# A change to a kernel

A Trainium2 kernel in Tile for eight cores. Each change is traced through the code before it is run; then its result is given, and at the end why.

## The inputs

From the reference program:

~~~python
D_MODEL = 1024
BATCH = 1
SEQ = 1024
DEPTH = 2
N_META = 16
D_CONV = 512
CONV_A_WIDTH = 3
DN_HEADS = 4
DN_HEAD_DIM = 128
DN_DIM = DN_HEADS * DN_HEAD_DIM
DN_CONV_WIDTH = 4
DN_CHUNK = 64
D_MIX = D_CONV + DN_DIM
IN_DIM = 3 * D_CONV + 4 * DN_DIM + 2 * DN_HEADS
SWA_HEADS = 16
SWA_KV_HEADS = 4
SWA_HEAD_DIM = 64
SWA_WINDOW = 128
SWA_BLOCK = 128
D_FF = 2816
FFN_CONV_WIDTH = 3
EPS = 1e-6
N_EVEN = (DEPTH + 1) // 2
N_ODD = DEPTH // 2
kernel_name = "hybrid_shortconv_gdn_swa_convffn_meta"
_drawn_inputs = setup_float32
def setup_float32(seed: int = 0) -> dict:
    key = jax.random.key(0)
    ks = jax.random.split(key, 24)
    nrm = lambda k, s, scale: jax.random.normal(k, s, jnp.float32) * scale
    gain = lambda k, s: 1.0 + 0.05 * jax.random.normal(k, s, jnp.float32)
    dt = jnp.exp(jax.random.uniform(ks[7], (N_EVEN, DN_HEADS), jnp.float32, np.log(1e-3), np.log(1e-1)))
    return {
        "x": nrm(ks[0], (BATCH, SEQ, D_MODEL), 1.0),
        "meta_tokens": nrm(ks[1], (N_META, D_MODEL), 1.0),
        "attn_norm_w": gain(ks[2], (DEPTH, D_MODEL)),
        "ffn_norm_w": gain(ks[3], (DEPTH, D_MODEL)),
        "mix_w_in": nrm(ks[4], (N_EVEN, D_MODEL, IN_DIM), D_MODEL ** -0.5),
        "conv_a_w": nrm(ks[5], (N_EVEN, CONV_A_WIDTH, D_CONV), CONV_A_WIDTH ** -0.5),
        "dn_conv_w": nrm(ks[6], (N_EVEN, DN_CONV_WIDTH, 3 * DN_DIM), DN_CONV_WIDTH ** -0.5),
        "dn_a_log": jnp.log(jax.random.uniform(ks[8], (N_EVEN, DN_HEADS), jnp.float32, 1.0, 16.0)),
        "dn_dt_bias": dt + jnp.log(-jnp.expm1(-dt)),
        "dn_norm_w": gain(ks[9], (N_EVEN, DN_HEAD_DIM)),
        "mix_w_out": nrm(ks[10], (N_EVEN, D_MIX, D_MODEL), D_MIX ** -0.5),
        "swa_wq": nrm(ks[11], (N_ODD, D_MODEL, SWA_HEADS * SWA_HEAD_DIM), D_MODEL ** -0.5),
        "swa_wk": nrm(ks[12], (N_ODD, D_MODEL, SWA_KV_HEADS * SWA_HEAD_DIM), D_MODEL ** -0.5),
        "swa_wv": nrm(ks[13], (N_ODD, D_MODEL, SWA_KV_HEADS * SWA_HEAD_DIM), D_MODEL ** -0.5),
        "swa_q_norm_w": gain(ks[14], (N_ODD, SWA_HEAD_DIM)),
        "swa_k_norm_w": gain(ks[15], (N_ODD, SWA_HEAD_DIM)),
        "swa_sinks": nrm(ks[16], (N_ODD, SWA_HEADS), 0.5),
        "swa_wo": nrm(ks[17], (N_ODD, SWA_HEADS * SWA_HEAD_DIM, D_MODEL), (SWA_HEADS * SWA_HEAD_DIM) ** -0.5),
        "ffn_w_up": nrm(ks[18], (DEPTH, D_MODEL, 2 * D_FF), D_MODEL ** -0.5),
        "ffn_conv_w": nrm(ks[19], (DEPTH, FFN_CONV_WIDTH, D_FF), FFN_CONV_WIDTH ** -0.5),
        "ffn_w_down": nrm(ks[20], (DEPTH, D_FF, D_MODEL), D_FF ** -0.5),
    }
def setup_float32(seed=0):
    import zlib
    import numpy as np
    out = dict(_drawn_inputs(seed))
    spreads = {}
    factors = {'swa_q_norm_w': 8.0, 'swa_k_norm_w': 8.0, 'swa_sinks': 8.0}
    for name, (base, spread) in spreads.items():
        noise = np.random.default_rng([zlib.crc32(name.encode()), seed]).standard_normal(out[name].shape)
        drawn = base * np.exp(spread * noise) if base else spread * noise
        out[name] = __import__('jax').numpy.asarray(drawn.astype(out[name].dtype))
    for name, factor in factors.items():
        out[name] = (out[name] * factor).astype(out[name].dtype)
    return out
def setup_inputs():
    return {k: jnp.asarray(v).astype(jnp.bfloat16) for k, v in setup_float32(0).items()}
~~~

## The kernel

This version passes the check below. Parts that the changes do not touch are left out, as marked.

~~~python
import numpy as np
import ml_dtypes
from concourse import mybir, bass
from concourse.libnrt import PhysicalAddress, get_dma_mask_from_physical, logical_to_physical_core_id
from concourse.kernels.custom_comms.operand import DstId, remote_transfer
BF = mybir.dt.bfloat16
F16 = mybir.dt.float16
F32 = mybir.dt.float32
AF = mybir.ActivationFunctionType
OP = mybir.AluOpType
GROUPS = [list(range(8))]
EPS = 1e-6
T = 520
C = 104
NCH = 5
HALO0 = 10
W0 = T + HALO0
HF = 8
EXT = 144
KW = 247
CAXES = ("core_b", "hbm")
NEG = -1e30
def input_shard_spec():
    return {
        "conv_a_w": (None, None, CAXES),
# ... lines 26 to 35 left out
    }
def _tables():
    bf = ml_dtypes.bfloat16
    ident = np.eye(128, dtype=bf)
# ... lines 40 to 68 left out
    sm = np.zeros((8, 128, 2), dtype=np.float32)
    sm[4:, :, 0] = 1.0
    sm[:4, :, 1] = 1.0
    return consts, triu, am, sm.reshape(8 * 128, 2)
def _send(tc, cc, sem, plan):
    for arm in tc.SwitchCoreId([mybir.EngineType.Pool], n=512):
        base = arm.logical - arm.logical % 8
        me = arm.logical % 8
        taken = 0
        trs = []
        todo = plan(me)
        order = sorted(range(len(todo)), key=lambda q: (todo[q][0] // 4 == me // 4))
        for q in order:
            dr, ne, src, dst = todo[q]
            pd = logical_to_physical_core_id((base + dr) % 128, arm.node_id_4 & 1, trn_type="TRN2")
            free = get_dma_mask_from_physical(arm.pa.phys, pd) & ~taken
            es = [e for e in range(16) if free >> e & 1][:ne]
            assert len(es) == ne, (me, dr, hex(free))
            m = sum(1 << e for e in es)
            taken |= m
            pa = PhysicalAddress.from_phys(pd)
            trs.append(remote_transfer(dst_ids=[DstId(rid=pa.rid, pnc=pa.pnc)], dma_engine_mask=m,
                                       remote_sem=sem.sem, src=src, dst=dst))
        if trs:
            cc.remote_dma_fused(trs)
def kernel(tc, ins, outs):
    nc = tc.nc
    consts_np, triu_np, am_np, sm_np = _tables()
    d_const = nc.inline_tensor(consts_np, name="k_const")
    d_triu = nc.inline_tensor(triu_np.reshape(128, -1), name="k_triu")
# ... lines 99 to 101 left out
    cc_ = pid % 4
    ss_ = pid // 4
    with tc.sbuf_pool(name="sb", bufs=1) as sb, tc.psum_pool(name="pp", bufs=1) as pp:
        stack = [sb]
        opened = {}
        def push(name):
            cm_ = tc.sbuf_pool(name=name, bufs=1, reuse_waits="tile")
            opened[name] = cm_
            stack.append(cm_.__enter__())
        def pop(name):
            stack.pop()
            opened[name].__exit__(None, None, None)
        def st(name, shape, dt=F16, **kw):
            return stack[-1].tile(shape, dt, name=name, **kw)
        def P2(name="p2"):
            return pp.tile([128, 2, 512], F32, name=name, tag="p2", bufs=3)
        def P1(name="p1", dt=F32):
            return pp.tile([128, 512 if dt == F32 else 1024], dt, name=name, tag="p1", bufs=2)
# ... lines 120 to 135 left out
        res = st("res", [128, 2, T], F32)
        id16 = st("id16", [128, 128])
        con = st("con", [128, 3 * 128 + 9 * C], BF)
        tri = st("tri", [128, 2, C], F32)
        sm = st("sm", [128, 2], F32)
        NR = 70
        pr = st("pr", [NR, 128], BF)
        prm = st("prm", [128, NR], F32)
        gsc = st("gsc", [C, 2], BF)
        snk = st("snk", [C, 4], BF)
        wout = st("wout", [128, 4, 2, 256], BF)
        wup = [st("wup0", [128, 8, 2, 704], BF), None]
        wdn = [st("wdn0", [128, 6, 4, 256], BF), None]
        onesF = st("onesF", [4, 128], F32)
        nc.gpsimd.memset(onesF[:], 1.0)
        eps4 = st("eps4", [128, 1], F32)
        nc.gpsimd.memset(eps4[:], 4 * EPS)
        push("pA0")
        hnT = st("hnT", [128, 8, W0])
        win = st("win", [128, 8, 7, 128], BF)
        wba = st("wba", [128, 8, 2], BF)
        dgc = st("dgc", [128, 15, 128], BF)
        xr = st("xr", [106, 5, 256], BF)
        push("pA1")
        x = ins["x"][0]
        meta = ins["meta_tokens"]
        dma = nc.sync.dma_start
        xt = st("xt", [106, 5, 1024], BF)
        fA = st("fA", [26, 1024], BF)
        fB = st("fB", [26, 1024], BF)
        nc.vector.memset(fA[:], 0.0)
        dma(out=xt[:, 1:5, :], in_=x[bass.ds(ss_ * 520 + 80, 424), :].rearrange("(t p) d -> p t d", p=106))
        dma(out=fA[10:26, :], in_=meta[:, :])
        dma(out=fB[:], in_=x[494:520, :])
        dma(out=xt[26:106, 0, :], in_=x[bass.ds(ss_ * 520, 80), :])
        dma(out=sm[:], in_=d_sm[bass.ds(pid * 128, 128), :])
        dma(out=con[:], in_=d_const[:, :])
        ident = con[:, 0:128]
        blk = con[:, 128:256]
        ones = con[:, 256:384]
        cm = con[:, 384:].rearrange("p (n c) -> p n c", n=9)
        dma(out=tri[:].rearrange("p a b -> p (a b)"), in_=d_triu[:, :])
        nc.gpsimd.memset(pr[:], 0.0)
        dma(out=pr[0:8, :], in_=ins["attn_norm_w"][0].rearrange("(k p) -> k p", p=128))
        dma(out=pr[8:10, :], in_=ins["ffn_norm_w"][0, bass.ds(cc_ * 256, 256)].rearrange("(k p) -> k p", p=128))
        dma(out=pr[10:12, :], in_=ins["attn_norm_w"][1, bass.ds(cc_ * 256, 256)].rearrange("(k p) -> k p", p=128))
        dma(out=pr[12:14, :], in_=ins["ffn_norm_w"][1, bass.ds(cc_ * 256, 256)].rearrange("(k p) -> k p", p=128))
        dma(out=pr[14:17, :], in_=ins["conv_a_w"][0])
        for g in range(3):
            dma(out=pr[17 + 4 * g:21 + 4 * g, :], in_=ins["dn_conv_w"][0][:, bass.ds(cc_ * 128 + 512 * g, 128)])
        dma(out=pr[29:30, :], in_=ins["dn_norm_w"][:, :])
        dma(out=pr[30:31, 0:64], in_=ins["swa_q_norm_w"][:, :])
        dma(out=pr[30:31, 64:128], in_=ins["swa_q_norm_w"][:, :])
        dma(out=pr[31:32, 0:64], in_=ins["swa_k_norm_w"][:, :])
        dma(out=pr[31:32, 64:128], in_=ins["swa_k_norm_w"][:, :])
        for l in range(2):
            for tp in range(3):
                r0 = 32 + 18 * l + 6 * tp
                dma(out=pr[r0:r0 + 5, :], in_=ins["ffn_conv_w"][l, tp, 0:640].rearrange("(k p) -> k p", p=128))
                dma(out=pr[r0 + 5:r0 + 6, 0:64], in_=ins["ffn_conv_w"][l, tp:tp + 1, 640:704])
        dma(out=gsc[:, 0:1], in_=ins["dn_a_log"][0:1, :].broadcast_to([C, 1]))
        dma(out=gsc[:, 1:2], in_=ins["dn_dt_bias"][0:1, :].broadcast_to([C, 1]))
        dma(out=snk[:], in_=ins["swa_sinks"][0:1, :].broadcast_to([C, 4]))
        wi = ins["mix_w_in"][0]
        wiv = wi[:, 0:3584].rearrange("(k p) (g f) -> p k g f", p=128, g=7)
        for g in (4, 3, 5, 0, 2, 1, 6):
            dma(out=win[:, :, g, :], in_=wiv[:, :, g, bass.ds(cc_ * 128, 128)])
        wbv = wi[:, 3584:3592].rearrange("(k p) (g f) -> p k g f", p=128, g=2)
        dma(out=wba[:, :, 0:1], in_=wbv[:, :, 0, bass.ds(cc_, 1)])
        dma(out=wba[:, :, 1:2], in_=wbv[:, :, 1, bass.ds(cc_, 1)])
        wov = ins["mix_w_out"][0].rearrange("(i c p) d -> p c i d", p=128, i=2)
        for i in range(2):
            dma(out=wout[:, :, i, :], in_=wov[:, :, i, :])
        def load_ffn(l):
            v = ins["ffn_w_up"][l].rearrange("(k p) (g f) -> p k g f", p=128, g=2)
            for k in range(8):
                dma(out=wup[l][:, k], in_=v[:, k, :, bass.ds(cc_ * 704, 704)])
            for q in range(4):
                col = ((pid + (1 + q)) % 4) * 256
                dma(out=wdn[l][:, 0:5, q, :],
                    in_=ins["ffn_w_down"][l, 0:640, bass.ds(col, 256)].rearrange("(k p) d -> p k d", p=128))
                dma(out=wdn[l][0:64, 5, q, :], in_=ins["ffn_w_down"][l, 640:704, bass.ds(col, 256)])
        load_ffn(0)
        with tc.collective(
            replica_groups=GROUPS,
            shared_outs=[rS[:], rBig[:], rR1[:]] + [t[:] for t in hx[:2] + hq + he + heq],
            sems=12,
        ) as cc:
            sems = list(cc.sems)
            def ag(src, dst_of, n_eng=4):
                return lambda r: [(4 * (r // 4) + j, n_eng, src, dst_of(r % 4)) for j in range(4)]
            V, A, PE, G = nc.vector, nc.scalar, nc.tensor, nc.gpsimd
            def rsq(o, i, **kw):
                A.activation(o, i, AF.Ln, **kw)
                A.activation(o, o, AF.Exp, scale=-0.5)
            V.tensor_scalar(out=fB[:], in0=fB[:], scalar1=sm[0:26, 0:1], scalar2=None, op0=OP.mult)
            V.scalar_tensor_tensor(out=xt[0:26, 0, :], in0=fA[:], scalar=sm[0:26, 1:2], in1=fB[:], op0=OP.mult, op1=OP.add)
            V.tensor_copy(id16[:], ident)
            ptp = P1("ptp", BF)
            PE.transpose(ptp[:, 0:NR], pr[:], ident[0:NR, 0:NR])
            V.tensor_copy(prm[:], ptp[:, 0:NR])
            V.tensor_scalar(out=prm[:, 30:31], in0=prm[:, 30:31], scalar1=0.125, scalar2=None, op0=OP.mult)
            ssq0 = st("ssq0", [106, 5], F32)
            junk = st("junk", [128, 1024])
            junk2 = st("junk2", [128, 1024])
            for t in (1, 2, 3, 4, 0):
                if t in (1, 3, 0):
                    A.activation(junk[0:106, :], xt[:, t, :], AF.Square, accum_out=ssq0[:, t:t + 1])
                else:
                    V.scalar_tensor_tensor(out=junk2[0:106, :], in0=xt[:, t, :], scalar=1.0, in1=xt[:, t, :],
                                           op0=OP.mult, op1=OP.mult, accum_out=ssq0[:, t:t + 1])
            rs0 = st("rs0", [106, 5], F32)
            V.tensor_scalar(out=rs0[:], in0=ssq0[:], scalar1=1.0 / 1024, scalar2=EPS, op0=OP.mult, op1=OP.add)
            rsq(rs0[:], rs0[:])
            xn = st("xn", [106, 5, 1024])
            for t in range(5):
                V.tensor_scalar(out=xn[:, t, :], in0=xt[:, t, :], scalar1=rs0[:, t:t + 1], scalar2=None, op0=OP.mult)
            for k in range(8):
                p = P1("pt", F16)
                for t in range(5):
                    PE.transpose(p[:, 106 * t:106 * t + 106], xn[:, t, 128 * k:128 * k + 128], id16[0:106, 0:106])
                if k % 2:
                    V.tensor_scalar(out=hnT[:, k, :], in0=p[:, 0:W0], scalar1=prm[:, k:k + 1], scalar2=None, op0=OP.mult)
                else:
                    A.activation(hnT[:, k, :], p[:, 0:W0], AF.Copy, scale=prm[:, k:k + 1])
            dma(out=xr[:], in_=xt[:, :, bass.ds(cc_ * 256, 256)])
            pop("pA1")
            push("pA2")
            def proj(g):
                p = P2(f"pj{g}")
                for hf in range(2):
                    for k in range(8):
                        PE.matmul(p[:, hf, 0:265], lhsT=win[:, k, g, :], rhs=hnT[:, k, 265 * hf:265 * hf + 265],
                                  start=(k == 0), stop=(k == 7))
                return p
            for q in range(15):
                col = 17 + q if q < 12 else 14 + (q - 12)
                G.tensor_scalar(out=dgc[:, q, :], in0=ident, scalar1=prm[:, col:col + 1], scalar2=None, op0=OP.mult)
            def conv(src, q0, taps):
                p = P2("pcv")
                for hf in range(2):
                    for tp in range(taps):
                        o = HALO0 - (taps - 1) + tp + 260 * hf
                        PE.matmul(p[:, hf, 0:260], lhsT=dgc[:, q0 + tp, :], rhs=src[:, o:o + 260],
                                  start=(tp == 0), stop=(tp == taps - 1))
                return p
            def v2(ap):
                return ap.rearrange("p (a b) -> p a b", a=2)
            def silu2(p, name, dt=F16):
                th = st(name + "_th", [128, T], F32, tag="th", bufs=2)
                A.activation(v2(th[:]), p[:, :, 0:260], AF.Tanh, scale=0.5)
                y = st(name, [128, T], dt)
                V.scalar_tensor_tensor(out=v2(y[:]), in0=v2(th[:]), scalar=1.0, in1=p[:, :, 0:260], op0=OP.add, op1=OP.mult)
                return y
            pba = P1("pba")
            for n in range(NCH):
                for k in range(8):
                    PE.matmul(pba[0:C, 2 * n:2 * n + 2], lhsT=hnT[:, k, HALO0 + C * n:HALO0 + C * n + C], rhs=wba[:, k, :],
                              start=(k == 0), stop=(k == 7))
            ba = pba[0:C, 0:10].rearrange("p (n a) -> p n a", a=2)
# ... lines 296 to 316 left out
            SL = [(n // 3, n % 3) for n in range(NCH)]
            BK = [(0, 0, 3), (1, 3, 2)]
            def slot(p, n, w=C, rows=128):
                b, q = SL[n]
                return p[0:rows, b, w * q:w * q + w]
            def bank(p, b, cnt, w=C, rows=128):
                return p[0:rows, b, 0:w * cnt].rearrange("p (n c) -> p n c", n=cnt)
            pdr = P2("pdr")
# ... lines 325 to 335 left out
            V.tensor_tensor(out=kdl, in0=dr[0:C, :, C - 1], in1=dcol, op=OP.subtract)
            A.activation(kdl, kdl, AF.Exp)
            edr = st("edr", [128, NCH, C], F32)
            A.activation(edr[:], dr[:], AF.Exp)
            DT = st("DT", [C, NCH, C], F32)
            V.tensor_tensor(out=DT[:], in0=dr[0:C], in1=dcol.unsqueeze(2).broadcast_to([C, NCH, C]), op=OP.subtract)
            V.tensor_scalar(out=DT[:], in0=DT[:], scalar1=0.0, scalar2=None, op0=OP.min)
            A.activation(DT[:], DT[:], AF.Exp)
            DTi = st("DTi", [C, NCH, C])
            V.tensor_tensor(out=DTi[:], in0=DT[:], in1=cm[0:C, 0:1, :].broadcast_to([C, NCH, C]), op=OP.mult)
            Wm = st("Wm", [C, NCH, C])
            V.tensor_tensor(out=Wm[:], in0=DTi[:], in1=cm[0:C, 1:2, :].broadcast_to([C, NCH, C]), op=OP.mult)
            for b, f, cnt in BK:
                V.tensor_tensor(out=Wm[:, f:f + cnt], in0=Wm[:, f:f + cnt], in1=bank(pbr, b, cnt, rows=C), op=OP.mult)
            def qk_path(g, q0, name, scl):
                p = proj(g)
                pb = st(name + "_p", [128, W0], tag="cvp", bufs=2)
                A.activation(v2(pb[:]), p[:, :, 0:265], AF.Copy)
                y = silu2(conv(pb, q0, 4), name + "_s")
                if scl is None:
                    return y
                sq = st(name + "_sq", [128, T], BF, tag="sqn", bufs=2)
                V.tensor_tensor(out=sq[:], in0=y[:], in1=y[:], op=OP.mult)
                pn = P2("pn")
                for hf in range(2):
                    PE.matmul(pn[:, hf, 0:260], lhsT=ones, rhs=sq[:, 260 * hf:260 * hf + 260], start=True, stop=True)
                rn = st(name + "_rn", [128, T], F32, tag="rnn", bufs=2)
                rsq(v2(rn[:]), pn[:, :, 0:260], bias=eps4[:])
                o = st(name, [128, NCH, C])
                V.scalar_tensor_tensor(out=o[:].rearrange("p a b -> p (a b)"), in0=y[:], scalar=scl, in1=rn[:],
                                       op0=OP.mult, op1=OP.mult)
                return o
            kT = qk_path(4, 4, "kT", 1.0)
            pkk = P2("pkk")
            for n in range(NCH):
                PE.matmul(slot(pkk, n, rows=C), lhsT=kT[:, n, :], rhs=kT[:, n, :], start=True, stop=True)
            AT = st("AT", [C, NCH, C])
            for b, f, cnt in BK:
                V.tensor_tensor(out=AT[:, f:f + cnt], in0=bank(pkk, b, cnt, rows=C), in1=Wm[:, f:f + cnt], op=OP.mult)
            ATm = st("ATm", [C, 7, NCH, C])
            for q in range(7):
                e = V if q < 2 else G
                e.tensor_tensor(out=ATm[:, q], in0=AT[:], in1=cm[0:C, 2 + q:3 + q, :].broadcast_to([C, NCH, C]), op=OP.mult)
            idb = ident[0:C, 0:C].unsqueeze(1)
            Y = st("Y0", [C, NCH, C], tag="invY", bufs=2)
            V.tensor_tensor(out=Y[:], in0=idb.broadcast_to([C, NCH, C]), in1=ATm[:, 0], op=OP.subtract)
            X = st("X0", [C, NCH, C], tag="invX", bufs=2)
            ptx = P1("ptx", F16)
            for n in range(NCH):
                PE.transpose(ptx[0:C, C * n:C * n + C], Y[:, n, :], id16[0:C, 0:C])
            V.tensor_copy(X[:].rearrange("p a b -> p (a b)"), ptx[0:C, 0:T])
            qT = qk_path(3, 0, "qT", 128 ** -0.5)
            vT = qk_path(5, 8, "vT", None)
            for q in range(1, 7):
                pP = P2("pP")
                R = st(f"R{q}", [C, NCH, C], tag="invR", bufs=2)
# ... lines 392 to 402 left out
                if q < 6:
# ... lines 404 to 409 left out
                    X = Xn
                Y = Yn
# ... lines 412 to 427 left out
            QK = st("QK", [C, NCH, C])
# ... lines 429 to 438 left out
            MT = st("MT", [128, NCH, 128])
# ... lines 440 to 445 left out
            SP = st("SP", [128, NCH + 1, 256])
# ... lines 447 to 463 left out
            cc.wait_inc(sems[0], 8, acquire=[rS[:]])
            gi = st("gi", [128, W0])
            pg = proj(0)
            A.activation(v2(gi[:]), pg[:, :, 0:265], AF.Copy)
            pg = proj(2)
            gh = st("gh", [128, W0])
            V.tensor_tensor(out=v2(gh[:]), in0=v2(gi[:]), in1=pg[:, :, 0:265], op=OP.mult)
            pca = conv(gh, 12, 3)
            ca = st("ca", [128, T])
            A.activation(v2(ca[:]), pca[:, :, 0:260], AF.Copy)
            def proj_main(g):
                p = P2(f"pj{g}")
                for hf in range(2):
                    for k in range(8):
                        PE.matmul(p[:, hf, 0:260], lhsT=win[:, k, g, :], rhs=hnT[:, k, HALO0 + 260 * hf:HALO0 + 260 * hf + 260],
                                  start=(k == 0), stop=(k == 7))
                return p
            pg = proj_main(1)
            ya = st("ya", [128, T], BF)
            V.tensor_tensor(out=v2(ya[:]), in0=v2(ca[:]), in1=pg[:, :, 0:260], op=OP.mult)
            _send(tc, cc, sems[1], ag(ya[:], lambda c: rYa[:, c]))
            cc.wait_inc(sems[1], 16, acquire=[rYa])
            pz = proj_main(6)
            z2 = silu2(pz, "z2")
            hw = st("hw", [128, 1], F32)
            V.tensor_scalar(out=hw[:], in0=prm[:, 29:30], scalar1=0.5, scalar2=None, op0=OP.mult)
            V.tensor_scalar(out=z2[:], in0=z2[:], scalar1=hw[:], scalar2=None, op0=OP.mult)
            for i in range(2):
                p = P1("prs", BF)
                for t in range(5):
                    PE.transpose(p[:, 106 * t:106 * t + 106], xr[:, t, 128 * i:128 * i + 128], ident[0:106, 0:106])
                A.activation(res[:, i, :], p[:, HALO0:W0], AF.Copy)
            pG = P2("pG")
            for n in range(NCH):
                PE.matmul(slot(pG, n), lhsT=uw[:, n, 128:256], rhs=QK[:, n, :], start=True, stop=True)
            GT = st("GT", [128, NCH, C])
            for b, f, cnt in BK:
                V.tensor_tensor(out=GT[:, f:f + cnt], in0=qd[:, f:f + cnt], in1=bank(pG, b, cnt), op=OP.subtract)
            pR = P2("pR")
            for n in range(NCH):
                PE.matmul(slot(pR, n), lhsT=SP[:, n, 128:256], rhs=GT[:, n, :], start=True, stop=True)
            RT = st("RT", [128, NCH, C])
            for b, f, cnt in BK:
                A.activation(RT[:, f:f + cnt], bank(pR, b, cnt), AF.Copy)
            sA = st("sA", [128, 128])
            V.tensor_scalar(out=sA[:], in0=rS[:], scalar1=sm[:, 0:1], scalar2=None, op0=OP.mult)
            pO = P2("pO")
            for n in range(NCH):
# ... lines 512 to 515 left out
            osq = st("osq", [128, NCH, C], BF)
            for b, f, cnt in BK:
                A.activation(osq[:, f:f + cnt], bank(pO, b, cnt), AF.Square)
            pn = P2("pno")
            for n in range(NCH):
                PE.matmul(slot(pn, n), lhsT=ones, rhs=osq[:, n, :], start=True, stop=True)
            orn = st("orn", [128, NCH, C], F32)
            yb = st("yb", [128, NCH, C])
            z3 = z2[:].rearrange("p (n c) -> p n c", n=NCH)
            for b, f, cnt in BK:
                V.tensor_scalar(out=orn[:, f:f + cnt], in0=bank(pn, b, cnt), scalar1=1.0 / 128, scalar2=EPS, op0=OP.mult, op1=OP.add)
                rsq(orn[:, f:f + cnt], orn[:, f:f + cnt])
                V.tensor_tensor(out=orn[:, f:f + cnt], in0=orn[:, f:f + cnt], in1=z3[:, f:f + cnt], op=OP.mult)
                V.tensor_tensor(out=yb[:, f:f + cnt], in0=orn[:, f:f + cnt], in1=bank(pO, b, cnt), op=OP.mult)
            _send(tc, cc, sems[2], ag(yb[:].rearrange("p a b -> p (a b)"), lambda c: rYb[:, c]))
            cc.wait_inc(sems[2], 16, acquire=[rYb])
            pop("pA2")
            pop("pA0")
            push("pB")
            wq = st("wq", [128, 8, 256], BF)
            dma(out=wq[:], in_=ins["swa_wq"][0].rearrange("(k p) f -> p k f", p=128))
            wkk = st("wkk", [128, 8, 128], BF)
            dma(out=wkk[:, :, 0:64], in_=ins["swa_wk"][0].rearrange("(k p) f -> p k f", p=128))
            dma(out=wkk[:, :, 64:128], in_=ins["swa_wk"][0].rearrange("(k p) f -> p k f", p=128))
            wv = st("wv", [128, 8, 64], BF)
            dma(out=wv[:], in_=ins["swa_wv"][0].rearrange("(k p) f -> p k f", p=128))
            amt = st("amt", [C, NCH, KW], BF)
            dma(out=amt[:].rearrange("p a b -> p (a b)"), in_=d_am[bass.ds(pid * C, C), :])
            wo = st("wo", [128, 4, 2, 256], BF)
            dma(out=wo[:].rearrange("p c i d -> p (c i) d"), in_=ins["swa_wo"][0].rearrange("(k p) d -> p k d", p=128))
            wup[1] = st("wup1", [128, 8, 2, 704], BF)
            wdn[1] = st("wdn1", [128, 6, 4, 256], BF)
            load_ffn(1)
            def out_proj(wt, rhs_of, order):
                ps = []
                for m in range(2):
                    p = P2(f"po{m}")
                    for hf in range(2):
                        for q, (i, c) in enumerate(order):
                            PE.matmul(p[:, hf, 0:260], lhsT=wt[:, c, i, 128 * m:128 * m + 128], rhs=rhs_of(i, c, hf),
                                      start=(q == 0), stop=(q == len(order) - 1))
                    ps.append(p)
                return ps
            hq_tiles = {}
            def residual_and_gather(idx, ps, wcol, sem_m, sem_e, last=False):
# ... lines 561 to 585 left out
                if n == HF:
                    V.tensor_copy(rowe[:], row[:, T - HF:T])
                else:
                    V.tensor_copy(rowe[:, 0:16], row[:, 0:16])
                    V.tensor_copy(rowe[:, 16:n], row[:, T - 128:T])
                def planr(r):
                    return [(4 * (r // 4) + j, 4, row[:], hq[idx][r % 4:r % 4 + 1, :]) for j in range(4)]
                def plane(r):
                    if r >= 4:
                        return []
                    return [(j, 2, ex_[:], he[idx][:, r]) for j in range(8)]
                def planq(r):
                    if r >= 4:
                        return []
                    return [(j, 2, rowe[:], heq[idx][r:r + 1, :]) for j in range(8)]
# ... lines 601 to 603 left out
                cc.wait_inc(sem_e, 32, acquire=[hq[idx][:], he[idx][:], heq[idx][:]])
                pb_ = P2("pbc")
                onesf = onesF
                for hf in range(2):
                    PE.matmul(pb_[:, hf, 0:260], lhsT=onesf[0:4, :], rhs=hq[idx][:, 260 * hf:260 * hf + 260], start=True, stop=True)
                PE.matmul(pb_[:, 0, 260:260 + n], lhsT=onesf[0:4, :], rhs=heq[idx][:], start=True, stop=True)
                rbc = st(f"rbc{idx}", [128, n + T], F32, tag="rbc")
                V.tensor_scalar(out=v2(rbc[:, n:]), in0=pb_[:, :, 0:260], scalar1=1.0 / 1024, scalar2=EPS, op0=OP.mult, op1=OP.add)
                V.tensor_scalar(out=rbc[:, 0:n], in0=pb_[:, 0, 260:260 + n], scalar1=1.0 / 1024, scalar2=EPS, op0=OP.mult, op1=OP.add)
                rsq(rbc[:], rbc[:])
                return rbc
            def ffn(l, idx, rbc, sem):
                H, E = hx[idx], he[idx]
                wu, wd = wup[l], wdn[l]
                cw = 32 + 18 * l
                V.tensor_scalar(out=rbc[:, 0:HF], in0=rbc[:, 0:HF], scalar1=sm[:, 0:1], scalar2=None, op0=OP.mult)
                push(f"pF{l}")
                act = st(f"act{l}", [128, 6, T], tag="act")
                KT = [(c, i) for c in range(4) for i in range(2)]
                def up(lhs_of, halo, M=128):
                    p = P2("pup")
                    for hf in range(2):
                        for q, (c, i) in enumerate(KT):
                            PE.matmul(p[0:M, hf, 0:260], lhsT=lhs_of(q), rhs=H[:, c, i, 260 * hf:260 * hf + 260],
                                      start=(q == 0), stop=(q == 7))
                    if halo:
                        for q, (c, i) in enumerate(KT):
                            PE.matmul(p[0:M, 0, 260:260 + HF], lhsT=lhs_of(q), rhs=E[:, c, i, :], start=(q == 0), stop=(q == 7))
                    return p
                for m in range(6):
                    M = 128 if m < 5 else 64
                    f0 = 128 * m
                    pg_ = up(lambda q: wu[:, q, 0, f0:f0 + M], True, M)
                    gs = st("gs", [128, HF + T], tag="gs", bufs=2)
                    V.tensor_tensor(out=gs[0:M, 0:HF], in0=pg_[0:M, 0, 260:260 + HF], in1=rbc[0:M, 0:HF], op=OP.mult)
                    V.tensor_tensor(out=v2(gs[0:M, HF:]), in0=pg_[0:M, :, 0:260], in1=v2(rbc[0:M, HF:]), op=OP.mult)
                    cv = st("cv", [128, T], F32, tag="cv", bufs=2)
# ... lines 641 to 653 left out
                for j in range(4):
                    for m in range(2):
                        p = P2("pdn")
                        for hf in range(2):
                            for k in range(6):
                                K = 128 if k < 5 else 64
# ... lines 660 to 669 left out
                    if j < 3:
                        def planj(r, j=j):
                            return [(4 * (r // 4) + (r % 4 + 1 + j) % 4, 16, pt[:, j], rR[l][:, j])]
                        _send(tc, cc, sem, planj)
# ... lines 674 to 681 left out
            ps = out_proj(wout, lambda i, c, hf: rY[i][:, c, 260 * hf:260 * hf + 260], [(i, c) for i in range(2) for c in range(4)])
            rbc = residual_and_gather(0, ps, 8, sems[3], sems[4])
            ps = ffn(0, 0, rbc, sems[5])
            rbc = residual_and_gather(1, ps, 10, sems[6], sems[7])
            H, E = hx[1], he[1]
            push("pAt")
            KT = [(c, i) for c in range(4) for i in range(2)]
            def qkv(lhs_of, M, ext):
                p = P2("pqkv")
                for hf in range(2):
                    for q, (c, i) in enumerate(KT):
                        PE.matmul(p[0:M, hf, 0:260], lhsT=lhs_of(q), rhs=H[:, c, i, 260 * hf:260 * hf + 260], start=(q == 0), stop=(q == 7))
                if ext:
                    for q, (c, i) in enumerate(KT):
                        PE.matmul(p[0:M, 0, 260:260 + EXT], lhsT=lhs_of(q), rhs=E[:, c, i, :], start=(q == 0), stop=(q == 7))
                return p
            def head_norm(src, n, wcol, scl, name):
                sq = st(name + "sq", [128, n], BF)
                G.tensor_tensor(out=sq[:], in0=src, in1=src, op=OP.mult)
                p = P2("phn")
                half = n // 2
                for hf in range(2):
                    PE.matmul(p[:, hf, 0:half], lhsT=blk, rhs=sq[:, half * hf:half * hf + half], start=True, stop=True)
                rn = st(name + "rn", [128, n], F32)
                V.tensor_scalar(out=v2(rn[:]), in0=p[:, :, 0:half], scalar1=1.0 / 64, scalar2=EPS, op0=OP.mult, op1=OP.add)
                rsq(rn[:], rn[:])
                o = st(name, [128, n])
                V.scalar_tensor_tensor(out=o[:], in0=src, scalar=prm[:, wcol:wcol + 1], in1=rn[:], op0=OP.mult, op1=OP.mult)
                return o
            pk = qkv(lambda q: wkk[:, q, :], 128, True)
            k1 = st("k1", [128, EXT + T])
            V.tensor_tensor(out=k1[:, 0:EXT], in0=pk[:, 0, 260:260 + EXT], in1=rbc[:, 0:EXT], op=OP.mult)
            V.tensor_tensor(out=v2(k1[:, EXT:]), in0=pk[:, :, 0:260], in1=v2(rbc[:, EXT:]), op=OP.mult)
            kn = head_norm(k1[:], EXT + T, 31, 1.0, "kn")
            kw = st("kw", [128, NCH, KW])
            for t in range(NCH):
                G.tensor_copy(kw[:, t, 0:231], kn[:, 17 + C * t:17 + C * t + 231])
                G.tensor_copy(kw[:, t, 231:KW], kn[:, 0:16])
            qn = []
            for m in range(2):
                pq_ = qkv(lambda q: wq[:, q, 128 * m:128 * m + 128], 128, False)
                q1 = st(f"q1{m}", [128, T])
                V.tensor_tensor(out=v2(q1[:]), in0=pq_[:, :, 0:260], in1=v2(rbc[:, EXT:]), op=OP.mult)
                qn.append(head_norm(q1[:], T, 30, 0.125, f"qn{m}"))
            pv_ = qkv(lambda q: wv[:, q, :], 64, True)
            v1 = st("v1", [64, EXT + T])
            V.tensor_tensor(out=v1[:, 0:EXT], in0=pv_[0:64, 0, 260:260 + EXT], in1=rbc[0:64, 0:EXT], op=OP.mult)
            V.tensor_tensor(out=v2(v1[:, EXT:]), in0=pv_[0:64, :, 0:260], in1=v2(rbc[0:64, EXT:]), op=OP.mult)
            vw = st("vw", [64, NCH, KW])
            vt = st("vt", [128, NCH, 2, 64])
# ... lines 732 to 810 left out
~~~

## The check

Each version is built for the chip and then run in the instruction-level simulator with its race detector on. The run must end, and the outputs must be finite and agree with the reference within bounds. A version can fail by a data race, a semaphore race, a deadlock, NaN or inf, wrong values, a read of memory that it has not written, or a refusal by the build. The simulator fills memory that was never written with NaN and refuses most reads of bytes that still belong to an earlier tile. Tile gives a tile its slot at its first write; tiles of one tag take their slots in the order in which the code first writes them, while other ready work may be reordered; a deadlock over slots is found when the kernel is built. The race detector takes semaphore waits and drains, with what follows from them, as order. Queue order serves between TensorE's matmuls and transposes, except in the row-tile case below; on another engine it does not order a compute instruction's write after an earlier compute instruction's read, whatever the distance. It also counts as data races, when nothing orders them, two engines on one PSUM bank and 32-partition quadrant, reads included; two matmuls from different row tiles of one tiling mode into one bank and quadrant; and two Pool instructions in which different Q7 cores both read or both write the same 16 partitions, the cores being counted from each operand's start partition. A wait on an engine's compute instruction covers its earlier compute instructions. Most reads of SBUF or PSUM bytes last written under another tensor's name are refused, padding included.

## Change 1, to the kernel above

~~~diff
--- before.py
+++ after.py
@@ -140,6 +140,8 @@
         sm = st("sm", [128, 2], F32)
         NR = 70
         pr = st("pr", [NR, 128], BF)
+        pr2 = st("pr2", [NR, 128], BF)
+        nc.gpsimd.memset(pr2[:], 0.0)
         prm = st("prm", [128, NR], F32)
         gsc = st("gsc", [C, 2], BF)
         snk = st("snk", [C, 4], BF)
@@ -148,8 +150,11 @@
         wdn = [st("wdn0", [128, 6, 4, 256], BF), None]
         onesF = st("onesF", [4, 128], F32)
         nc.gpsimd.memset(onesF[:], 1.0)
-        eps4 = st("eps4", [128, 1], F32)
-        nc.gpsimd.memset(eps4[:], 4 * EPS)
+        mhalf = st("mhalf", [128, 1], F32)
+        nc.gpsimd.memset(mhalf[:], -0.5)
+        epc = st("epc", [128, 2], F32)
+        nc.gpsimd.memset(epc[:, 0:1], EPS)
+        nc.gpsimd.memset(epc[:, 1:2], 4 * EPS)
         push("pA0")
         hnT = st("hnT", [128, 8, W0])
         win = st("win", [128, 8, 7, 128], BF)
@@ -164,45 +169,57 @@
         fA = st("fA", [26, 1024], BF)
         fB = st("fB", [26, 1024], BF)
         nc.vector.memset(fA[:], 0.0)
-        dma(out=xt[:, 1:5, :], in_=x[bass.ds(ss_ * 520 + 80, 424), :].rearrange("(t p) d -> p t d", p=106))
-        dma(out=fA[10:26, :], in_=meta[:, :])
-        dma(out=fB[:], in_=x[494:520, :])
+        xc = bass.ds(cc_ * 256, 256)
+        dma(out=xt[:, 1, :], in_=x[bass.ds(ss_ * 520 + 80, 106), :])
+        dma(out=xt[:, 2, :], in_=x[bass.ds(ss_ * 520 + 186, 106), :])
+        nc.scalar.dma_start(out=con[:], in_=d_const[:, :])
+        dma(out=xt[:, 3, :], in_=x[bass.ds(ss_ * 520 + 292, 106), :])
+        nc.gpsimd.memset(pr[:], 0.0)
+        nc.scalar.dma_start(out=pr[0:8, :], in_=ins["attn_norm_w"][0].rearrange("(k p) -> k p", p=128))
+        dma(out=xt[:, 4, :], in_=x[bass.ds(ss_ * 520 + 398, 106), :])
+        nc.scalar.dma_start(out=fB[:], in_=x[494:520, :])
+        nc.scalar.dma_start(out=fA[10:26, :], in_=meta[:, :])
         dma(out=xt[26:106, 0, :], in_=x[bass.ds(ss_ * 520, 80), :])
         dma(out=sm[:], in_=d_sm[bass.ds(pid * 128, 128), :])
-        dma(out=con[:], in_=d_const[:, :])
+        wi = ins["mix_w_in"][0]
+        wiv = wi[:, 0:3584].rearrange("(k p) (g f) -> p k g f", p=128, g=7)
+        def load_win(g):
+            dma(out=win[:, :, g, :], in_=wiv[:, :, g, bass.ds(cc_ * 128, 128)])
+        load_win(4)
+        dma(out=pr[17:29, :],
+            in_=ins["dn_conv_w"][0].rearrange("t (g f) -> g t f", g=3)[:, :, bass.ds(cc_ * 128, 128)])
+        load_win(3)
+        load_win(5)
+        wbv = wi[:, 3584:3592].rearrange("(k p) (g f) -> p k g f", p=128, g=2)
+        dma(out=wba[:, :, 0:1], in_=wbv[:, :, 0, bass.ds(cc_, 1)])
+        dma(out=wba[:, :, 1:2], in_=wbv[:, :, 1, bass.ds(cc_, 1)])
+        nc.scalar.dma_start(out=tri[:].rearrange("p a b -> p (a b)"), in_=d_triu[:, :])
         ident = con[:, 0:128]
         blk = con[:, 128:256]
         ones = con[:, 256:384]
         cm = con[:, 384:].rearrange("p (n c) -> p n c", n=9)
-        dma(out=tri[:].rearrange("p a b -> p (a b)"), in_=d_triu[:, :])
-        nc.gpsimd.memset(pr[:], 0.0)
-        dma(out=pr[0:8, :], in_=ins["attn_norm_w"][0].rearrange("(k p) -> k p", p=128))
-        dma(out=pr[8:10, :], in_=ins["ffn_norm_w"][0, bass.ds(cc_ * 256, 256)].rearrange("(k p) -> k p", p=128))
-        dma(out=pr[10:12, :], in_=ins["attn_norm_w"][1, bass.ds(cc_ * 256, 256)].rearrange("(k p) -> k p", p=128))
-        dma(out=pr[12:14, :], in_=ins["ffn_norm_w"][1, bass.ds(cc_ * 256, 256)].rearrange("(k p) -> k p", p=128))
-        dma(out=pr[14:17, :], in_=ins["conv_a_w"][0])
-        for g in range(3):
-            dma(out=pr[17 + 4 * g:21 + 4 * g, :], in_=ins["dn_conv_w"][0][:, bass.ds(cc_ * 128 + 512 * g, 128)])
-        dma(out=pr[29:30, :], in_=ins["dn_norm_w"][:, :])
-        dma(out=pr[30:31, 0:64], in_=ins["swa_q_norm_w"][:, :])
-        dma(out=pr[30:31, 64:128], in_=ins["swa_q_norm_w"][:, :])
-        dma(out=pr[31:32, 0:64], in_=ins["swa_k_norm_w"][:, :])
-        dma(out=pr[31:32, 64:128], in_=ins["swa_k_norm_w"][:, :])
+        nc.scalar.dma_start(out=gsc[:, 0:1], in_=ins["dn_a_log"][0:1, :].broadcast_to([C, 1]))
+        nc.scalar.dma_start(out=gsc[:, 1:2], in_=ins["dn_dt_bias"][0:1, :].broadcast_to([C, 1]))
+        nc.scalar.dma_start(out=pr[14:17, :], in_=ins["conv_a_w"][0])
+        nc.scalar.dma_start(out=pr[29:30, :], in_=ins["dn_norm_w"][:, :])
+        for g in (0, 2, 1, 6):
+            load_win(g)
+        dma(out=pr2[8:10, :], in_=ins["ffn_norm_w"][0, bass.ds(cc_ * 256, 256)].rearrange("(k p) -> k p", p=128))
+        dma(out=pr2[10:12, :], in_=ins["attn_norm_w"][1, bass.ds(cc_ * 256, 256)].rearrange("(k p) -> k p", p=128))
+        dma(out=pr2[12:14, :], in_=ins["ffn_norm_w"][1, bass.ds(cc_ * 256, 256)].rearrange("(k p) -> k p", p=128))
+        dma(out=xr[:, 1:5, :], in_=x[bass.ds(ss_ * 520 + 80, 424), xc].rearrange("(t p) d -> p t d", p=106))
+        dma(out=xr[26:106, 0, :], in_=x[bass.ds(ss_ * 520, 80), xc])
+        dma(out=xr[0:26, 0, :], in_=xt[0:26, 0, xc])
+        sd = nc.scalar.dma_start
+        for q in range(2):
+            sd(out=pr2[30:31, 64 * q:64 * q + 64], in_=ins["swa_q_norm_w"][:, :])
+            sd(out=pr2[31:32, 64 * q:64 * q + 64], in_=ins["swa_k_norm_w"][:, :])
         for l in range(2):
             for tp in range(3):
                 r0 = 32 + 18 * l + 6 * tp
-                dma(out=pr[r0:r0 + 5, :], in_=ins["ffn_conv_w"][l, tp, 0:640].rearrange("(k p) -> k p", p=128))
-                dma(out=pr[r0 + 5:r0 + 6, 0:64], in_=ins["ffn_conv_w"][l, tp:tp + 1, 640:704])
-        dma(out=gsc[:, 0:1], in_=ins["dn_a_log"][0:1, :].broadcast_to([C, 1]))
-        dma(out=gsc[:, 1:2], in_=ins["dn_dt_bias"][0:1, :].broadcast_to([C, 1]))
-        dma(out=snk[:], in_=ins["swa_sinks"][0:1, :].broadcast_to([C, 4]))
-        wi = ins["mix_w_in"][0]
-        wiv = wi[:, 0:3584].rearrange("(k p) (g f) -> p k g f", p=128, g=7)
-        for g in (4, 3, 5, 0, 2, 1, 6):
-            dma(out=win[:, :, g, :], in_=wiv[:, :, g, bass.ds(cc_ * 128, 128)])
-        wbv = wi[:, 3584:3592].rearrange("(k p) (g f) -> p k g f", p=128, g=2)
-        dma(out=wba[:, :, 0:1], in_=wbv[:, :, 0, bass.ds(cc_, 1)])
-        dma(out=wba[:, :, 1:2], in_=wbv[:, :, 1, bass.ds(cc_, 1)])
+                sd(out=pr2[r0:r0 + 5, :], in_=ins["ffn_conv_w"][l, tp, 0:640].rearrange("(k p) -> k p", p=128))
+                sd(out=pr2[r0 + 5:r0 + 6, 0:64], in_=ins["ffn_conv_w"][l, tp:tp + 1, 640:704])
+        sd(out=snk[:], in_=ins["swa_sinks"][0:1, :].broadcast_to([C, 4]))
         wov = ins["mix_w_out"][0].rearrange("(i c p) d -> p c i d", p=128, i=2)
         for i in range(2):
             dma(out=wout[:, :, i, :], in_=wov[:, :, i, :])
@@ -225,40 +242,31 @@
             def ag(src, dst_of, n_eng=4):
                 return lambda r: [(4 * (r // 4) + j, n_eng, src, dst_of(r % 4)) for j in range(4)]
             V, A, PE, G = nc.vector, nc.scalar, nc.tensor, nc.gpsimd
-            def rsq(o, i, **kw):
-                A.activation(o, i, AF.Ln, **kw)
-                A.activation(o, o, AF.Exp, scale=-0.5)
+            def rsq(o, i, scale, eps):
+                e = {EPS: 0, 4 * EPS: 1}[eps]
+                A.activation(o, i, AF.Sqrt, scale=scale, bias=epc[0:o.shape[0], e:e + 1])
+                V.reciprocal(o, o)
             V.tensor_scalar(out=fB[:], in0=fB[:], scalar1=sm[0:26, 0:1], scalar2=None, op0=OP.mult)
             V.scalar_tensor_tensor(out=xt[0:26, 0, :], in0=fA[:], scalar=sm[0:26, 1:2], in1=fB[:], op0=OP.mult, op1=OP.add)
             V.tensor_copy(id16[:], ident)
             ptp = P1("ptp", BF)
-            PE.transpose(ptp[:, 0:NR], pr[:], ident[0:NR, 0:NR])
-            V.tensor_copy(prm[:], ptp[:, 0:NR])
-            V.tensor_scalar(out=prm[:, 30:31], in0=prm[:, 30:31], scalar1=0.125, scalar2=None, op0=OP.mult)
+            PE.transpose(ptp[:, 0:8], pr[0:8, :], ident[0:8, 0:8])
+            V.tensor_copy(prm[:, 0:8], ptp[:, 0:8])
             ssq0 = st("ssq0", [106, 5], F32)
             junk = st("junk", [128, 1024])
-            junk2 = st("junk2", [128, 1024])
+            rs0 = st("rs0", [106, 5], F32)
+            xn = st("xn", [106, 5, 1024])
             for t in (1, 2, 3, 4, 0):
-                if t in (1, 3, 0):
-                    A.activation(junk[0:106, :], xt[:, t, :], AF.Square, accum_out=ssq0[:, t:t + 1])
-                else:
-                    V.scalar_tensor_tensor(out=junk2[0:106, :], in0=xt[:, t, :], scalar=1.0, in1=xt[:, t, :],
-                                           op0=OP.mult, op1=OP.mult, accum_out=ssq0[:, t:t + 1])
-            rs0 = st("rs0", [106, 5], F32)
-            V.tensor_scalar(out=rs0[:], in0=ssq0[:], scalar1=1.0 / 1024, scalar2=EPS, op0=OP.mult, op1=OP.add)
-            rsq(rs0[:], rs0[:])
-            xn = st("xn", [106, 5, 1024])
-            for t in range(5):
+                A.activation(junk[0:106, :], xt[:, t, :], AF.Square, accum_out=ssq0[:, t:t + 1])
+                V.tensor_scalar(out=rs0[:, t:t + 1], in0=ssq0[:, t:t + 1], scalar1=1.0 / 1024, scalar2=EPS, op0=OP.mult, op1=OP.add)
+                G.tensor_tensor(out=rs0[:, t:t + 1], in0=rs0[:, t:t + 1], in1=mhalf[0:106, :], op=OP.pow)
                 V.tensor_scalar(out=xn[:, t, :], in0=xt[:, t, :], scalar1=rs0[:, t:t + 1], scalar2=None, op0=OP.mult)
-            for k in range(8):
                 p = P1("pt", F16)
-                for t in range(5):
-                    PE.transpose(p[:, 106 * t:106 * t + 106], xn[:, t, 128 * k:128 * k + 128], id16[0:106, 0:106])
-                if k % 2:
-                    V.tensor_scalar(out=hnT[:, k, :], in0=p[:, 0:W0], scalar1=prm[:, k:k + 1], scalar2=None, op0=OP.mult)
-                else:
-                    A.activation(hnT[:, k, :], p[:, 0:W0], AF.Copy, scale=prm[:, k:k + 1])
-            dma(out=xr[:], in_=xt[:, :, bass.ds(cc_ * 256, 256)])
+                for k in range(8):
+                    PE.transpose(p[:, 106 * k:106 * k + 106], xn[:, t, 128 * k:128 * k + 128], id16[0:106, 0:106])
+                p3 = p[:, 0:848].rearrange("p (k t) -> p k t", k=8)
+                V.tensor_tensor(out=hnT[:, :, 106 * t:106 * t + 106], in0=p3,
+                                in1=prm[:, 0:8].unsqueeze(2).broadcast_to([128, 8, 106]), op=OP.mult)
             pop("pA1")
             push("pA2")
             def proj(g):
@@ -268,6 +276,9 @@
                         PE.matmul(p[:, hf, 0:265], lhsT=win[:, k, g, :], rhs=hnT[:, k, 265 * hf:265 * hf + 265],
                                   start=(k == 0), stop=(k == 7))
                 return p
+            ptp = P1("ptp1", BF)
+            PE.transpose(ptp[:, 0:30], pr[0:30, :], ident[0:30, 0:30])
+            V.tensor_copy(prm[:, 14:30], ptp[:, 14:30])
             for q in range(15):
                 col = 17 + q if q < 12 else 14 + (q - 12)
                 G.tensor_scalar(out=dgc[:, q, :], in0=ident, scalar1=prm[:, col:col + 1], scalar2=None, op0=OP.mult)
@@ -360,7 +371,7 @@
                 for hf in range(2):
                     PE.matmul(pn[:, hf, 0:260], lhsT=ones, rhs=sq[:, 260 * hf:260 * hf + 260], start=True, stop=True)
                 rn = st(name + "_rn", [128, T], F32, tag="rnn", bufs=2)
-                rsq(v2(rn[:]), pn[:, :, 0:260], bias=eps4[:])
+                rsq(v2(rn[:]), pn[:, :, 0:260], 1.0, 4 * EPS)
                 o = st(name, [128, NCH, C])
                 V.scalar_tensor_tensor(out=o[:].rearrange("p a b -> p (a b)"), in0=y[:], scalar=scl, in1=rn[:],
                                        op0=OP.mult, op1=OP.mult)
@@ -488,6 +499,11 @@
             hw = st("hw", [128, 1], F32)
             V.tensor_scalar(out=hw[:], in0=prm[:, 29:30], scalar1=0.5, scalar2=None, op0=OP.mult)
             V.tensor_scalar(out=z2[:], in0=z2[:], scalar1=hw[:], scalar2=None, op0=OP.mult)
+            ptp = P1("ptp2", BF)
+            PE.transpose(ptp[:, 0:NR], pr2[:], ident[0:NR, 0:NR])
+            V.tensor_copy(prm[:, 8:14], ptp[:, 8:14])
+            V.tensor_copy(prm[:, 30:NR], ptp[:, 30:NR])
+            V.tensor_scalar(out=prm[:, 30:31], in0=prm[:, 30:31], scalar1=0.125, scalar2=None, op0=OP.mult)
             for i in range(2):
                 p = P1("prs", BF)
                 for t in range(5):
@@ -523,8 +539,7 @@
             yb = st("yb", [128, NCH, C])
             z3 = z2[:].rearrange("p (n c) -> p n c", n=NCH)
             for b, f, cnt in BK:
-                V.tensor_scalar(out=orn[:, f:f + cnt], in0=bank(pn, b, cnt), scalar1=1.0 / 128, scalar2=EPS, op0=OP.mult, op1=OP.add)
-                rsq(orn[:, f:f + cnt], orn[:, f:f + cnt])
+                rsq(orn[:, f:f + cnt], bank(pn, b, cnt), 1.0 / 128, EPS)
                 V.tensor_tensor(out=orn[:, f:f + cnt], in0=orn[:, f:f + cnt], in1=z3[:, f:f + cnt], op=OP.mult)
                 V.tensor_tensor(out=yb[:, f:f + cnt], in0=orn[:, f:f + cnt], in1=bank(pO, b, cnt), op=OP.mult)
             _send(tc, cc, sems[2], ag(yb[:].rearrange("p a b -> p (a b)"), lambda c: rYb[:, c]))
@@ -608,9 +623,8 @@
                     PE.matmul(pb_[:, hf, 0:260], lhsT=onesf[0:4, :], rhs=hq[idx][:, 260 * hf:260 * hf + 260], start=True, stop=True)
                 PE.matmul(pb_[:, 0, 260:260 + n], lhsT=onesf[0:4, :], rhs=heq[idx][:], start=True, stop=True)
                 rbc = st(f"rbc{idx}", [128, n + T], F32, tag="rbc")
-                V.tensor_scalar(out=v2(rbc[:, n:]), in0=pb_[:, :, 0:260], scalar1=1.0 / 1024, scalar2=EPS, op0=OP.mult, op1=OP.add)
-                V.tensor_scalar(out=rbc[:, 0:n], in0=pb_[:, 0, 260:260 + n], scalar1=1.0 / 1024, scalar2=EPS, op0=OP.mult, op1=OP.add)
-                rsq(rbc[:], rbc[:])
+                rsq(rbc[:, 0:n], pb_[:, 0, 260:260 + n], 1.0 / 1024, EPS)
+                rsq(v2(rbc[:, n:]), pb_[:, :, 0:260], 1.0 / 1024, EPS)
                 return rbc
             def ffn(l, idx, rbc, sem):
                 H, E = hx[idx], he[idx]
@@ -703,8 +717,7 @@
                 for hf in range(2):
                     PE.matmul(p[:, hf, 0:half], lhsT=blk, rhs=sq[:, half * hf:half * hf + half], start=True, stop=True)
                 rn = st(name + "rn", [128, n], F32)
-                V.tensor_scalar(out=v2(rn[:]), in0=p[:, :, 0:half], scalar1=1.0 / 64, scalar2=EPS, op0=OP.mult, op1=OP.add)
-                rsq(rn[:], rn[:])
+                rsq(v2(rn[:]), p[:, :, 0:half], 1.0 / 64, EPS)
                 o = st(name, [128, n])
                 V.scalar_tensor_tensor(out=o[:], in0=src, scalar=prm[:, wcol:wcol + 1], in1=rn[:], op0=OP.mult, op1=OP.mult)
                 return o
~~~

### Trace

1. The hunks in diff order:
- `pr2` [70,128] BF is new, with a Pool memset. `eps4` gives way to `mhalf` [128,1] and `epc` [128,2].
- The loads are reordered over the SP and ACT queues. `xt` is loaded per t. `pr` is split into `pr` (rows 0-7, 14-29) and `pr2` (rows 8-13, 30-67). `dn_conv_w` becomes one DMA. `xr` is loaded by three DMAs, two from `x` and one from `xt[0:26, 0, xc]`.
- `rsq` becomes Sqrt on ACT plus `V.reciprocal`.
- The first norm runs per t, with a Pool `pow`, eight transposes into one `pt` tile and one wide multiply into `hnT`. `junk2` and the late `dma(out=xr[:], ...)` go.
- `ptp1` and `ptp2` (tag `p1`) fill `prm[:, 14:30]`, then 8:14 and 30:70.
- The `rsq` calls in `qk_path`, the output norm, `rbc` and `head_norm` are rewritten.

2. Space. `pr2` costs 256 B per partition, `mhalf` 32 B, `epc` 32 B, less 32 B for `eps4`, since each SBUF tile is padded to a multiple of 32 B. `junk2`, 2048 B, leaves pA1. Growth outside pA1 is about 288 B, which is small.

3. `pr` and `prm`. Do all used columns of `prm` get a value first? `PE.transpose(ptp[:, 0:8], pr[0:8, :], ...)` reads rows loaded from `attn_norm_w`, and `hnT` uses columns 0:8. The later transpose reads `pr[0:30, :]`; rows 8:14 hold the zeros of `nc.gpsimd.memset(pr[:], 0.0)`, and rows 14:17, 17:29 and 29 are loaded. It copies out 14:30 before `dgc` reads columns 14-28. Columns 8:14 and 30:70 come from `pr2`, whose memset precedes its loads, so the unloaded half of each sixth FFN row and rows 68-69 are zero. Column 29 is read for `hw` after `ptp1`. Columns 8 and 30 onward are read only after `ptp2`, in the residual, FFN and attention parts. Written throughout.

4. The `dn_conv_w` DMA. The source view is "t (g f) -> g t f" cut to [3,4,128]; the destination `pr[17:29, :]` is [12,128]. Order g-major then t gives row 17 + 4g + t, the same rows as the old loop. Both sides have 1536 elements. The ranks differ, and whether the builder accepts that cannot be settled from the printed lines; the Trainium skill does not say.

5. The per-t norm. For t = 1: `ssq0[:, 1:2]` by ACT, `rs0[:, 1:2]` by Vector, then Pool raises it to `mhalf[0:106, :]`, which the memset to -0.5 wrote. Pool's operands are all in SBUF, so the ban on PSUM access is respected. The value is (mean + EPS)^-0.5. The Trainium skill does not say whether Pool takes `pow`.

6. The transposes. `p` is F16 [128,1024], 2048 B, one bank; k = 7 ends at 106*7 + 106 = 848, inside it. Each region is 106 columns, 212 B, starting on a 4-byte boundary with an even count, so the pairs of 2-byte elements stay aligned (the Trainium skill's PSUM page gives that condition). `p3` is [128,8,106], and the broadcast of `prm[:, 0:8]` matches. `hnT[:, :, 106 * t:...]` ends at 530 = W0 for t = 4; the loop visits all five t, so `hnT` is complete. Only one tensor input lies in PSUM.

7. `rsq`. `epc[0:o.shape[0], e:e + 1]`: both columns are memset. The calls pass EPS or 4 * EPS, which are the dictionary's keys. ACT reads PSUM and writes F32 SBUF; `V.reciprocal(o, o)` works in place on the same SBUF. In `rbc` the two calls cover `0:n` and `n:n + T`. The result is 1/sqrt(scale * in + eps), the same quantity that Ln and Exp formed. In the output norm `bank(pn, b, cnt)` is [128,cnt,104], like `orn`.

8. `win` and `wba`. g runs 4, 3, 5, 0, 2, 1, 6, all seven, so each group is loaded once and under its own name before `proj(g)`. `wba` gets both columns. `con`, `tri`, `gsc` and `snk` are each still loaded once. Their uses come later in the code.

9. `xr`. `xr[:, 1:5, :]` reads DRAM `x` rows ss*520 + 80 onward, the same rows as `xt[:, 1:5, :]`. `xr[26:106, 0, :]` reads rows ss*520 to ss*520 + 79. Does `xr[0:26, 0, :]`, taken from `xt[0:26, 0, xc]`, find written bytes? The writers of `xt` above that line are `xt[:, 1, :]` to `xt[:, 4, :]` and `xt[26:106, 0, :]`. None touches partitions 0-25 of slot t = 0. The only writer of those bytes is `V.scalar_tensor_tensor(out=xt[0:26, 0, :], in0=fA[:], ...)`, which stands inside the collective block, after all the loads.

10. Could dependency tracking still put that Vector write first? Tile derives the edges from the order in which the code issues accesses. Here the read comes first, so the edge is write after read: the Vector instruction must wait for the DMA. The reorder freedom does not reverse it. Before the change the line `dma(out=xr[:], in_=xt[:, :, bass.ds(cc_ * 256, 256)])` stood after the transposes, hence after the write; that line is removed and nothing refills `xr[0:26, 0, :]`.

11. Is the bad part used? `PE.transpose(p[:, 106 * t:...], xr[:, t, ...], ident[0:106, 0:106])` at t = 0 reads partitions 0-25, and `res` takes `p[:, HALO0:W0]`, columns 10 onward, including 10-25. On cores 0-3 those are the meta tokens; on the others, the end of the preceding rows. Perhaps NaN in one row would also spoil the other outputs in that column block; this trace does not settle it. The stale rows thus reach the residual.

12. Which class? `xt` lies in `pA1`, entered early, and no line printed writes these 26 partitions of slot 0 before the DMA on any schedule. The first event is the DMA reading bytes never written; NaN in `res` is its consequence.

13. The rest. `ptp1` and `ptp2` take tag `p1` with two slots; each is copied out straight after its transpose, so a slot frees. The removed `junk2` has no other reader. `fB` and `fA` are loaded before their Vector uses, with `memset(fA[:], 0.0)` covering the rows outside 10:26.

14. Weighing: the read in step 9 occurs on every schedule and on every core. The rank difference in step 4 and the Pool `pow` in step 5 are only possible refusals. The forecast is a read of unwritten memory by `dma(out=xr[0:26, 0, :], in_=xt[0:26, 0, xc])`, with NaN as the form it might also be reported in.

Verdict before the run: it reads memory that it has not written, or goes out of bounds (chance of passing: 4 in 100).

### Result

The version read memory that it had not written, or went out of bounds.

~~~text
concourse.bass_interp.WorkerFailure: Worker process crashed during simulation: 1 (exit code 1), 2 (exit code 1), 3 (exit code 1), 4 (exit code 1), 5 (exit code 1), 6 (exit code 1), 7 (exit code 1), 8 (exit code 1)
Worker 1 raised RuntimeError: Attempt to read data for sbuf tensor xt_148 (id: 41) accessed memory that's uninitialized
(The other workers' errors are in this exception's `raised`, and on stderr.)
~~~

## Trying a fix

Step 9 already found this fault: the uninitialized `xt_148` of worker 1's message is `xt`, read by the DMA that fills `xr[0:26, 0, :]`. A repair can issue that DMA after the Vector write of `xt[0:26, 0, :]` and before `pop("pA1")`.

~~~diff
--- before.py
+++ after.py
@@ -210,5 +210,4 @@
         dma(out=xr[:, 1:5, :], in_=x[bass.ds(ss_ * 520 + 80, 424), xc].rearrange("(t p) d -> p t d", p=106))
         dma(out=xr[26:106, 0, :], in_=x[bass.ds(ss_ * 520, 80), xc])
-        dma(out=xr[0:26, 0, :], in_=xt[0:26, 0, xc])
         sd = nc.scalar.dma_start
         for q in range(2):
@@ -249,4 +248,5 @@
             V.tensor_scalar(out=fB[:], in0=fB[:], scalar1=sm[0:26, 0:1], scalar2=None, op0=OP.mult)
             V.scalar_tensor_tensor(out=xt[0:26, 0, :], in0=fA[:], scalar=sm[0:26, 1:2], in1=fB[:], op0=OP.mult, op1=OP.add)
+            dma(out=xr[0:26, 0, :], in_=xt[0:26, 0, xc])
             V.tensor_copy(id16[:], ident)
             ptp = P1("ptp", BF)
~~~

The DMA now reads bytes that the Vector instruction has just written, and Tile makes it wait for that write. `xr` lies in `pA0`, so it outlives `pA1`, and the reuse of `xt` must wait for the DMA. No space or semaphore count changes. The remaining risk is a second fault that the early stop hid, in the rewritten `rsq`, the Pool `pow` or the left-out lines; it looks small. Chance of passing: 84 in 100.

The patched version passed the check.

The run confirms the cause: moving this one DMA behind the combine was the whole patch, and the check passed, though the patched version was not run on a chip. The patch cures the fault, since the DMA now reads written bytes. It gives up the early issue of the load for 26 of the 106 partitions of slot 0, which now waits for the combine; the other two `xr` loads stay hoisted. No other printed place needs mending.

## Why change 1 failed

The rule, that a read of unwritten bytes such as this DMA's is refused, comes from the check. Before the change the code itself protected the lines: `dma(out=xr[:], in_=xt[:, :, bass.ds(cc_ * 256, 256)])` was issued after the combine and the transposes, so Tile made it wait for the combine's write.

A chip would be harmed too, by the code: stale SBUF bytes go to `xr` and on into `res`, with no later refill. Not run on a chip.

The trace in hindsight. Step 9 decided it, and step 10 fixed the order. One false phrase in step 9: the combine stands "after all the loads"; the `swa_wq`, `swa_wk`, `swa_wv`, `swa_wo` and `load_ffn(1)` loads come later in the code, and the true fact needed is only that it follows the `xr` DMA. Step 11's claim that NaN in one row "would also spoil the other outputs" was a guess that the verdict did not need. The results settle two open doubts for the build and the check: the [3,4,128] source into [12,128] rows (step 4) and Pool `OP.pow` (step 5), since the patched version keeps both and passed. On a chip they remain not run.

To carry over. When a read of an on-chip tile is moved earlier in the code, list which instruction writes each part that it reads, and check that each write whose value it needs still stands before the moved read.
